# A change to a kernel

A Trainium2 kernel in raw Bass. Each change is traced through the code before it is run; then its result is given, and at the end why.

## The inputs

From the reference program:

~~~python
D_MODEL = 2048
BATCH = 1
SEQ = 512
DEPTH = 1
PLE_DIM = 256
MLA_HEADS = 8
QK_NOPE = 128
QK_ROPE = 64
V_HEAD = 128
Q_LORA = 512
KV_LORA = 256
ROPE_THETA = 10000.0
Q_BLOCK = 128
SGU_GROUPS = 8
SGU_GROUP_DIM = 128
CHUNK = 128
MLA_WIDTH = MLA_HEADS * V_HEAD
SGU_WIDTH = SGU_GROUPS * SGU_GROUP_DIM
MIX_WIDTH = MLA_WIDTH + SGU_WIDTH
OFF_CKV = Q_LORA
OFF_KR = Q_LORA + KV_LORA
OFF_U = OFF_KR + QK_ROPE
OFF_V = OFF_U + SGU_WIDTH
IN_COLS = OFF_V + SGU_WIDTH
PEER_HEADS = 8
PEER_KEYS = 128
PEER_QDIM = 256
PEER_TOPK = 16
N_EXPERTS = PEER_KEYS * PEER_KEYS
EPS = 1e-6
kernel_name = "hymba_mla_sgu_peer_ple_block"
_drawn_inputs = setup_inputs
def setup_inputs(seed: int = 0) -> dict:
    key = jax.random.key(seed)
    ks = iter(jax.random.split(key, 40))
    def nrm(shape, scale):
        return jax.random.normal(next(ks), shape, dtype=jnp.float32) * scale
    def gain(shape):
        return 1.0 + nrm(shape, 0.02)
    L = DEPTH
    x = nrm((BATCH, SEQ, D_MODEL), 1.0)
    p = nrm((DEPTH, BATCH, SEQ, PLE_DIM), 1.0)
    positions = (jax.random.randint(next(ks), (BATCH, 1), 0, 4096, dtype=jnp.int32)
                 + jnp.arange(SEQ, dtype=jnp.int32)[None, :])
    return {
        "x": x,
        "p": p,
        "positions": positions,
        "g_mix": gain((L, D_MODEL)),
        "w_in": nrm((L, D_MODEL, IN_COLS), D_MODEL ** -0.5),
        "g_cq": gain((L, Q_LORA)),
        "w_uq": nrm((L, Q_LORA, MLA_HEADS * (QK_NOPE + QK_ROPE)), Q_LORA ** -0.5),
        "g_ckv": gain((L, KV_LORA)),
        "w_ukv": nrm((L, KV_LORA, MLA_HEADS * (QK_NOPE + V_HEAD)), KV_LORA ** -0.5),
        "g_ln_sgu": gain((L, SGU_GROUPS, SGU_GROUP_DIM)),
        "b_ln_sgu": nrm((L, SGU_GROUPS, SGU_GROUP_DIM), 0.02),
        "w_sgu": nrm((L, SGU_GROUPS, CHUNK, CHUNK), CHUNK ** -0.5),
        "b_sgu": gain((L, SGU_GROUPS, CHUNK)),
        "g_out_attn": gain((L, MLA_WIDTH)),
        "g_out_sgu": gain((L, SGU_WIDTH)),
        "w_out": nrm((L, MIX_WIDTH, D_MODEL), MIX_WIDTH ** -0.5),
        "g_ffn": gain((L, D_MODEL)),
        "w_peer_q": nrm((L, D_MODEL, PEER_HEADS * PEER_QDIM), D_MODEL ** -0.5),
        "peer_k1": nrm((L, PEER_HEADS, PEER_KEYS, PEER_QDIM // 2), (PEER_QDIM // 2) ** -0.5),
        "peer_k2": nrm((L, PEER_HEADS, PEER_KEYS, PEER_QDIM // 2), (PEER_QDIM // 2) ** -0.5),
        "peer_u": nrm((L, N_EXPERTS, D_MODEL), D_MODEL ** -0.5),
        "peer_v": nrm((L, N_EXPERTS, D_MODEL), PEER_HEADS ** -0.5),
        "g_ple": gain((L, D_MODEL)),
        "w_ple_gate": nrm((L, D_MODEL, D_MODEL), D_MODEL ** -0.5),
        "w_ple_proj": nrm((L, PLE_DIM, D_MODEL), PLE_DIM ** -0.5),
        "g_final": gain((D_MODEL,)),
    }
def setup_inputs(seed=0):
    import zlib
    import numpy as np
    out = dict(_drawn_inputs(seed))
    spreads = {}
    factors = {'g_cq': 3.633,
     'g_ckv': 2.765,
     'g_ln_sgu': 23.554,
     'b_ln_sgu': 25.01,
     'b_sgu': 16.718,
     'g_out_attn': 10.805,
     'g_out_sgu': 11.006,
     'g_ffn': 10.756,
     'g_ple': 64.0,
     'g_final': 7.494}
    for name, (base, spread) in spreads.items():
        noise = np.random.default_rng([zlib.crc32(name.encode()), seed]).standard_normal(out[name].shape)
        drawn = base * np.exp(spread * noise) if base else spread * noise
        out[name] = __import__('jax').numpy.asarray(drawn.astype(out[name].dtype))
    for name, factor in factors.items():
        out[name] = (out[name] * factor).astype(out[name].dtype)
    return out
~~~

## The kernel

This version passes the check below. Parts that the changes do not touch are left out, as marked.

~~~python
import math
import concourse.bass as bass
from concourse import mybir
from contextlib import ExitStack, contextmanager
P = 128
T = 512
NT = T // P
D = 2048
KD = D // P
HEADS = 8
ROPE_D = 64
QL, KVL = 512, 256
KQ, KKV = QL // P, KVL // P
SGU_TILES = 8
# ... lines 15 to 27 stand in the diff
BACK = [0, 1, 2, 3]
WIDE = 2048 // GROUP
HEAD_U = 4
ROUTE_U = HEAD_U * HEADS
ADDS_FIRST = 164
FIRST_PICK, LAST_PICK = ROUTE_U + 4, KEYS - GROUP - 2
U_PICKS, LATE = 64, 4
FIRST_SLOT = 2
def u_step(c):
    if c > KEYS - GROUP:
        return 2 * (U_PICKS - LATE) + min(c - KEYS + GROUP, 2 * LATE)
# ... lines 39 to 42 left out
ROW_AT, ROW_USED, ROW_TURN = [], [], []
# ... lines 44 to 88 left out
class Steps:
    def __init__(self, eng, sem):
        self.eng, self.sem, self.base, self.k = eng, sem, 0, 0
    def did(self, ins):
        ins.then_inc(self.sem, 1)
        self.k += 1
    def settle(self):
        self.eng.wait_ge(self.sem, self.base + self.k)
# ... lines 97 to 104 left out
def trunk_layer(nc, a, stream, out, gates_dram, pre_dram):
    F, R, U32, I32 = mybir.dt.float32, mybir.dt.float32r, mybir.dt.uint32, mybir.dt.int32
    ACT = mybir.ActivationFunctionType
    ALU = mybir.AluOpType
    AX = mybir.AxisListType.X
    base = (nc.sbuf_base + 31) // 32 * 32
    KB = 1024
    def at(name, shape, dt, offset):
        return nc.alloc_sbuf_tensor_at(name, [P] + shape, dt, offset=base + offset)
    H0, A0, RING0, W0, M0, C0 = 0, 32 * KB, 96 * KB, 144 * KB, 176 * KB, 192 * KB
    hT = at("hT", [KD, T], F, H0)
# ... lines 116 to 143 left out
    actH = [at(f"actH{i}", [GROUP, TA], R, ACT_AT[i]) for i in range(2)]
    actL = [at(f"actL{i}", [GROUP, TA], R, ACT_AT[i] + 12 * KB) for i in range(2)]
    rows = [at(f"rows{i}", [2, D], F, o) for i, o in enumerate((W0, W0 + 16 * KB, W0 + 32 * KB, A0, A0 + 16 * KB))]
    gain_row = at("gain_row", [D], F, W0 + 24 * KB)
    b_rep = at("b_rep", [KD, P], F, W0 + 16 * KB)
    b_early = at("b_early", [KD, T], F, A0)
    b_acc = at("b_acc", [KD, P], F, A0 + 48 * KB)
# ... lines 151 to 180 left out
    tmp = [at(f"tmp{i}", [T], F, C0 + 2 * KB * i) for i in range(2)]
    sq = [at(f"sq{i}", [T], F, C0 + (4 + 2 * i) * KB) for i in range(2)]
    gates_r = at("gates_r", [NT, P], F, C0)
    idx_d = at("idx_d", [NTD, P], U32, C0 + 2 * KB)
    idx_s = at("idx_s", [P], U32, C0 + 2 * KB + 1536)
    pre_in = [at(f"pre_in{i}", [TD], F, C0 + 2 * KB * i) for i in range(2)]
    gate_in = [at(f"gate_in{i}", [TD], F, C0 + 4 * KB + 1536 * i) for i in range(2)]
    ut = [at(f"ut{i}", [TD], F, C0 + 7 * KB + 1536 * i) for i in range(2)]
    ssum = at("ssum", [T], F, C0 + 8 * KB)
    rstd = at("rstd", [T], F, C0 + 10 * KB)
# ... lines 191 to 200 stand in the diff
    pick_w = at("pick_w", [P], F, C0 + 13 * KB + 512)
    ones = at("ones", [P], F, C0 + 14 * KB)
    gains = at("gains", [NGAINS], F, C0 + 14 * KB + 512)
    smax = at("smax", [32], F, C0 + 14 * KB + 864)
    nbias = at("nbias", [32], F, C0 + 14 * KB + 992)
    rsum = at("rsum", [32], F, C0 + 14 * KB + 1120)
    rinv = at("rinv", [32], F, C0 + 14 * KB + 1248)
    idx_e = at("idx_e", [P], U32, C0 + 14 * KB + 864)
    held = at("held", [1], F, C0 + 14 * KB + 1376)
    rtok = at("rtok", [NT], F, C0 + 14 * KB + 1408)
    tok_base = at("tok_base", [NT], F, C0 + 14 * KB + 1440)
    zeros = at("zeros", [256], F, H0 + 31 * KB)
    ctx = ExitStack()
    with ctx:
        ps = ctx.enter_context(nc.psum_tensor("ps", [P, 8, 512], F))
        def sem(name):
            return ctx.enter_context(nc.semaphore(name))
# ... lines 218 to 248 left out
        keys_loaded = sem("keys_loaded")
        pq_copied, ps_done, tops_done, gate_sub, gate_exp, routed = (
            sem("pq_copied"), sem("ps_done"), sem("tops_done"), sem("gate_sub"), sem("gate_exp"), sem("routed"))
        zeros_set = sem("zeros_set")
        gates_zeroed = [sem(f"gates_zeroed{i}") for i in range(2)]
        gates_added = [sem(f"gates_added{i}") for i in range(2)]
        gates_loaded = [sem(f"gates_loaded{i}") for i in range(2)]
        gelu_done, act_gated, act_whi, act_wlo, h_acc, h_seeded = (
            sem("gelu_done"), sem("act_gated"), sem("act_whi"), sem("act_wlo"), sem("h_acc"), sem("h_seeded"))
        gain_row_loaded, tok_done_h, tok_copied, a_tok_ready = (
            sem("gain_row_loaded"), sem("tok_done_h"), sem("tok_copied"), sem("a_tok_ready"))
# ... lines 260 to 267 stand in the diff
        sig_done, h_gated = sem("sig_done"), sem("h_gated")
        row_summed, row_mean, row_root, row_diag, row_spread = (
            sem("row_summed"), sem("row_mean"), sem("row_root"), sem("row_diag"), sem("row_spread"))
        out_ready, out_stored = sem("out_ready"), sem("out_stored")
        block = ctx.enter_context(nc.Block())
        a_tok = ps[:, 0:4, :].rearrange("p b (c d) -> p (b c) d", c=4)
        def rstd_of(name):
            return {"cq": rstdL, "ckv": rstdL, "sgu": rstdB}.get(name, rstd)
        def head_rows(h):
            return slice(64 * (h % 2), 64 * (h % 2) + 64)
        def gain(name, k):
# ... lines 279 to 291 left out
        def _(sp):
            def load(n, src, parity):
# ... lines 294 to 298 left out
                sp.dma_start(raw[parity][:, :], src).then_inc(raw_loaded[parity], 16)
            sp.dma_start(raw[0][:, 0:1024], stream["v"][0, :, 0:1024]).then_inc(first_loaded, 16)
            sp.dma_start(gains[:, :], a["gains"]).then_inc(gains_loaded, 16)
            for i in range(8):
                sp.dma_start(hT[:, 2 * i:2 * i + 2, :], a["x"][:, 2 * i:2 * i + 2, :]).then_inc(x_loaded[i], 16)
# ... lines 304 to 334 left out
            for c in range(KEYS - GROUP, KEYS):
                load(nu + c, stream["pu"][c, :, :], c % 2)
                if c == KEYS - GROUP:
                    for b in range(2):
                        sp.wait_ge(gates_added[b], 16 * NTD * TOPK * HEADS // 2)
                    sp.wait_ge(b_loaded, 32 * SETS)
# ... lines 341 to 370 left out
            for j in range(2):
                load(S0["proj"] + j, stream["proj"][j, :, :], j)
            with sp.Fori(0, 8) as i:
                for j in range(2):
                    load(S0["gate"] + 2 * i + j, stream["gate"][2 * i + j, :, :], j)
            for half in range(2):
                t = slice(256 * half, 256 * half + 256)
                for i in range(4):
                    sp.wait_ge(out_ready, 16 * half + 4 * i + 4)
                    sp.dma_start(out[:, 4 * i:4 * i + 4, t], hT[:, 4 * i:4 * i + 4, t]).then_inc(out_stored, 16)
            sp.wait_ge(out_stored, 16 * 8)
# ... lines 382 to 387 stand in the diff
                                    base=0, pattern=[[-1, P]], channel_multiplier=1).then_inc(causal_built, 1)
            for dst, src in ((ident[:, :], a["consts"][:, 0:128]), (iota[:, :], a["consts"][:, 128:128 + TOPK])):
                pool.dma_start(dst, src).then_inc(consts_loaded, 16)
            pool.dma_start(tok_base[:, :], a["consts"][:, 386:390]).then_inc(consts_loaded, 16)
            pool.wait_ge(act_lo, 8)
            pool.dma_start(wsT[:, :, :], a["ws"]).then_inc(rows_loaded, 16)
            pool.dma_start(sgu_rows[:, :, :, :].rearrange("p a b c -> p (a b c)"),
                           a["rows"].partition_broadcast(P)).then_inc(rows_loaded, 16)
            pool.wait_ge(rows_loaded, 32)
            nc.gpsimd.affine_select(out=wsT[:, :, :], in_=wsT[:, :, :], compare_op=ALU.is_ge, fill=0.0,
                                    base=0, pattern=[[0, 8], [1, P]], channel_multiplier=-1).then_inc(ws_masked, 1)
# ... lines 399 to 405 left out
            fills = -(-KEYS * TD // 2048)
            for i in range(fills):
                if i >= 2:
                    pool.wait_ge(gates_zeroed[i % 2], 16 * (i // 2))
                w = min(2048, KEYS * TD - 2048 * i)
                pool.dma_start(blank[:, 2048 * i:2048 * i + w].rearrange("p (a b) -> p a b", b=256),
                               zeros[:, :].unsqueeze(1).to_broadcast([P, w // 256, 256])).then_inc(gates_zeroed[i % 2], 16)
# ... lines 413 to 420 left out
            for i in (3, 0, 1, 2):
                if i == 0:
                    pool.wait_ge(score_done, HEADS * NT)
                pool.dma_start(hT[:, 4 * i:4 * i + 4, :], a["x"][:, 4 * i:4 * i + 4, :]).then_inc(x_again, 16)
# ... lines 425 to 429 left out
            def add_gates(n):
                h, r = divmod(n, NTD * TOPK)
                t, k = divmod(r, TOPK)
                if r == 0:
                    pool.wait_ge(routed, h + 1)
                    if h >= 1:
                        pool.wait_ge(gates_added[(h - 1) % 2], 16 * NTD * TOPK * ((h + 1) // 2))
                c = h * TOPK + k
                m = min(P, TD - t * P)
                pool.indirect_dma_start(
                    out=gates_flat, out_offset=bass.IndirectOffsetOnAxis(ap=idx_d[0:m, t, c:c + 1], axis=0),
                    in_=gates_r[0:m, t, c:c + 1], in_offset=None, compute_op=ALU.add).then_inc(gates_added[h % 2], 16)
# ... lines 442 to 445 left out
            def ids_of(j):
                return idx_s[:, j:j + 1] if j < A_PICKS else idx_b[:, j - A_PICKS:j - A_PICKS + 1]
# ... lines 448 to 453 left out
            def gather_u(j):
                if j == U_PICKS:
                    pool.wait_ge(b_tok_ready, 1)
                if j == A_PICKS:
                    pool.wait_ge(b_loaded, 32 * SETS)
# ... lines 459 to 469 left out
            def apply_gates(c, b):
                pool.wait_ge(pre_loaded[b], (c - b) * 8 + 16)
                pool.wait_ge(gates_loaded[b], (c - b) * 8 + 16)
                nc.gpsimd.tensor_tensor(pre_in[b][:, :], pre_in[b][:, :], gate_in[b][:, :], ALU.mult).then_inc(act_gated, 1)
            for j in range(U_PICKS - LATE + 1):
                gather(j)
                if j >= 1:
                    for n in range(added, min(added + 4, HEADS * NTD * TOPK)):
                        add_gates(n)
                        added = n + 1
            assert added == HEADS * NTD * TOPK
# ... lines 481 to 497 left out
        def _(act):
# ... lines 499 to 509 left out
            def square(name, k, src):
# ... lines 511 to 513 left out
                A(sq[k0(k) % 2][:, :], src, ACT.Square).then_inc(sq_ready, 1)
            def root(name):
                act.wait_ge(mean_ready, NORMS[name] + 1)
                dst = rstd_of(name)
                A(dst[:, :], dst[:, :], ACT.Sqrt).then_inc(root_ready, 1)
# ... lines 519 to 521 left out
            def gain_hi(name, k):
                A(aH[:, k, :], hT[:, k, :], ACT.Copy, scale=gain(name, k)).then_inc(act_hi, 1)
# ... lines 524 to 540 left out
            for k in range(2):
                square("mix", k, hT[:, k, :])
                first_hi_of(8 + k)
            act.wait_ge(consts_loaded, 48)
            A(identR[:, :], ident[:, :], ACT.Copy)
            act.wait_ge(causal_built, 1)
            A(causalR[:, :], rstd[:, 0:P], ACT.Copy).then_inc(consts_ready, 1)
            hi(2, 0, CUM[0])
            for k in range(2, 8):
                square("mix", k, hT[:, k, :])
                first_hi_of(8 + k)
            for k in range(8, KD):
                square("mix", k, hT[:, k, :])
# ... lines 554 to 610 left out
            for s in range(2):
                n = S0["ukv"] + s
                hi(n + 1, (n + 1) % 2, CUM[n - 1])
                for m in range(8):
                    act.wait_ge(tile_done, CUM[n - 1] + m + 1)
                    dst = kT[:, m, :] if s == 0 else vA[:, m % 4, 512 * (m // 4):512 * (m // 4) + 512]
                    A(dst, ps[:, 4 + m % 4, :], ACT.Copy).then_inc(kv_copied, 1)
# ... lines 618 to 662 left out
            def mixed_square(i, j):
                act.wait_ge(h_mixed, 2 * i + j + 1)
                act.wait_ge(sq_added, N_SQ["ffn"] - 1 + 2 * i + j)
                A(sq[j][:, :], hT[:, 2 * i + j, :], ACT.Square).then_inc(sq_ready, 1)
# ... lines 667 to 720 left out
            for r in range(4):
                act.wait_ge(b_tok_done, r + 1)
                A(b_early[:, 4 * r:4 * r + 4, TA:T], ps[:, r, :].rearrange("p (a b) -> p a b", a=4), ACT.Copy).then_inc(b_tok_early, 1)
# ... lines 724 to 728 left out
            def weight_hi(c, j, b, src):
                act.wait_ge(act_gated, c + 1)
                A(actH[b][:, j, 0:TD], src[:, :], ACT.Copy).then_inc(act_whi, 1)
            u_beat(ROUTE_U, 0, nu + ROUTE_U, 0)
            gate_exps(HEADS - 1)
            for r in range(4):
                act.wait_ge(tok_done_h, r + 1)
                A(hT[:, 4 * r:4 * r + 4, TA:T], ps[:, r, :].rearrange("p (a b) -> p a b", a=4), ACT.Copy).then_inc(tok_copied, 1)
            u_beat(ROUTE_U + 1, 1, nu + ROUTE_U + 1, 0)
            def weigh_pick(j):
                act.wait_ge(dot_done, j + 1)
                if j < A_PICKS:
                    d, w, g = dots[:, j:j + 1], pick_w[:, j:j + 1], gates_r[:, NTD, j:j + 1]
                else:
                    i = j - A_PICKS
                    d, w, g = dots_b[:, i:i + 1], pick_wb[:, i:i + 1], gates_b[:, i:i + 1]
                A(d, d, ACT.Gelu_apprx_tanh).then_inc(dot_gelu, 1)
                act.wait_ge(dot_gelu, j + 1)
                if j == A_PICKS:
                    act.wait_ge(b_loaded, 32 * SETS)
                A(w, d, ACT.Copy, scale=g).then_inc(pick_weighed, 1)
# ... lines 750 to 758 stand in the diff
                    act.wait_ge(routed, HEADS)
                if 0 <= c - ROUTE_U - 6 < SETS:
                    bring_set(c - ROUTE_U - 6)
                for o in range(u_step(c), u_step(c + 1)):
                    if o % 2 == 0:
                        weigh_pick(o // 2)
            for c in range(KEYS - GROUP, KEYS):
                u_beat(c, c % 2, nu + c, 0)
                weight_hi(c - KEYS + GROUP, c - KEYS + GROUP, 0, pre_in[c % 2])
                for o in range(u_step(c), u_step(c + 1)):
# ... lines 769 to 771 left out
            def seed(v):
                k = v % KD
                act.wait_ge(h_acc, v - 3)
                A(ps[:, 4 + k % 4, 0:TD], hT[:, k, 0:TD], ACT.Copy).then_inc(h_seeded, 1)
            def unload(v):
# ... lines 777 to 779 left out
                A(hT[:, k, 0:TD], ps[:, 4 + k % 4, 0:TD], ACT.Copy).then_inc(h_acc, 1)
# ... lines 781 to 785 left out
            def v_beat(g, q, b, m, i, tail=False):
                hi(nv + GROUP * g + q + 1, (q + 1) % 2, CUM[m + q - 1] + 4 * GROUP * i)
                turn(KD * g + 2 * q - 1)
                if isinstance(g, int) and (g, q) == (0, 0):
                    gelu(KEYS - 1, 1)
                    store_chunk(KEYS - 1, 1)
                    act.wait_ge(b_tok_early, 4)
                    A(b_tok[:, :, :], b_early[:, :, TA:T], ACT.Copy).then_inc(b_tok_ready, 1)
# ... lines 794 to 804 left out
                        v_beat(2 * i + 1 + b, q, 1 - b, nv + GROUP * (2 * i + 1 + b), 0)
            g = NGROUPS - 1
            for q in range(GROUP):
                v_beat(g, q, 1, nv + GROUP * g, 0, tail=True)
                if q == 1:
                    for r in range(4):
                        act.wait_ge(back_done, r + 1)
                        A(hT[:, 4 * r:4 * r + 4, TA:T], ps[:, BACK[r], :].rearrange("p (a b) -> p a b", a=4),
                          ACT.Copy).then_inc(back_copied, 1)
                    act.wait_ge(back_copied, 4)
                if q == 5:
# ... lines 816 to 822 stand in the diff
                    gain_hi("ple", k)
            act.wait_ge(h_acc, 16 * g + KD)
            square("ple", KD - 1, hT[:, KD - 1, :])
            gain_hi("ple", KD - 1)
            for s in range(2):
                n = S0["proj"] + s
                if s == 1:
                    root("ple")
                hi(n + 1, (n + 1) % 2, CUM[n - 1])
                for m in range(8):
                    act.wait_ge(tile_done, CUM[n - 1] + m + 1)
                    A(projT[:, 8 * s + m, :], ps[:, 4 + m % 4, :], ACT.Copy).then_inc(proj_copied, 1)
            def gate_tile(i, j):
# ... lines 836 to 842 left out
                A(sq[j][:, :], hT[:, 2 * i + j, :], ACT.Square).then_inc(sq_ready, 1)
# ... lines 844 to 850 left out
            for half in range(2):
                t = slice(256 * half, 256 * half + 256)
                for j in range(2):
# ... lines 854 to 858 left out
                    A(sq[j][:, t], hT[:, 14 + j, t], ACT.Square).then_inc(sq_ready, 1)
                row_root_of(2 + half, slice(2 * half, 2 * half + 2))
        @block.vector
        def _(dve):
# ... lines 863 to 866 left out
            def lo(n, parity):
                dve.wait_ge(hi_ready, n + 1)
                src = raw[raw_at(n) if isinstance(n, int) else parity]
                V.tensor_tensor(wL[parity][:, :], src[:, :], wH[parity][:, :].bitcast(F), ALU.subtract).then_inc(lo_ready, 1)
            def add_square(name, k, first=False, par=None):
# ... lines 872 to 878 left out
                else:
                    dve.wait_ge(sq_added, n)
                    V.tensor_tensor(ssum[:, :], ssum[:, :], s[:, :], ALU.add).then_inc(sq_added, 1)
            def mean_of(name, width, bank):
                dst = rstd_of(name)
                dve.wait_ge(sum_done, NORMS[name] + 1)
                V.tensor_scalar(dst[:, :], ps[:, bank, :], 1.0 / width, EPS, ALU.mult, ALU.add).then_inc(mean_ready, 1)
            def row_mean_of(n, width, bank, t):
                dve.wait_ge(row_summed, n)
                V.tensor_scalar(rtok[:, t], ps[:, bank, t], 1.0 / width, EPS, ALU.mult, ALU.add).then_inc(row_mean, 1)
            def row_inverse(n, t, diag=diag):
                dve.wait_ge(row_root, n)
                st.did(V.reciprocal(rtok[:, t], rtok[:, t]))
                st.settle()
                count = t.stop - t.start
                V.tensor_tensor(diag[:, t, :], ident[:, :].unsqueeze(1).to_broadcast([P, count, P]),
                                rtok[:, t].unsqueeze(2).to_broadcast([P, count, P]), ALU.mult).then_inc(row_diag, 1)
            def inverse_root(name, width, bank):
                mean_of(name, width, bank)
                dst = rstd_of(name)
                dve.wait_ge(root_ready, NORMS[name] + 1)
                V.reciprocal(dst[:, :], dst[:, :]).then_inc(rstd_ready, 1)
                dve.wait_ge(rstd_ready, NORMS[name] + 1)
            def gain_lo(name, k):
                dve.wait_ge(act_hi, N_SC[name] + k + 1)
                V.scalar_tensor_tensor(aL[:, k, :], hT[:, k, :], gain(name, k), aH[:, k, :].bitcast(F),
                                       ALU.mult, ALU.subtract).then_inc(act_lo, 1)
# ... lines 906 to 937 left out
            def layer_norm(t):
# ... lines 939 to 941 left out
                st.settle()
                for g in range(8):
                    st.did(V.bn_aggr(ln_mv[:, g, :], ln_stats[:, g, :]))
                st.settle()
# ... lines 946 to 948 left out
                st.settle()
                for g in range(8):
                    v = vtok[:, t, g * P:(g + 1) * P]
                    st.did(V.tensor_scalar(v, v, ln_mv[:, g, 0:1], ln_rstd[:, g:g + 1], ALU.subtract, ALU.mult))
                st.settle()
                v = vtok[:, t, :]
                st.did(V.tensor_tensor(v, v, sgu_rows[:, 1, :, :].rearrange("p a b -> p (a b)"), ALU.mult))
                st.settle()
                V.tensor_tensor(v, v, sgu_rows[:, 2, :, :].rearrange("p a b -> p (a b)"), ALU.add).then_inc(v_ready, 1)
            for j in range(7):
# ... lines 959 to 963 left out
                V.tensor_tensor(cT[:, j, :], ps[:, 6 + j % 2, :], rstd[:, :], ALU.mult).then_inc(c_copied, 1)
                if j < 4:
                    add_square("cq", j, first=j == 0)
            def angle(dst, quarter):
                st.did(V.tensor_scalar(tmp[1][:, :], tmp[0][:, :], 1.0 / (2 * PI), quarter, ALU.mult, ALU.add))
                st.settle()
                st.did(V.tensor_scalar(tmp[1][:, :], tmp[1][:, :], ROUND, None, ALU.add))
                st.settle()
                st.did(V.tensor_scalar(tmp[1][:, :], tmp[1][:, :], ROUND, None, ALU.subtract))
                st.settle()
                src = tmp[0]
                for part in two_pi_parts():
                    st.did(V.scalar_tensor_tensor(dst[:, :], tmp[1][:, :], -part, src[:, :], ALU.mult, ALU.add))
                    st.settle()
                    src = dst
                st.did(V.tensor_scalar(dst[:, :], dst[:, :], quarter * 2 * PI, PI_BELOW, ALU.add, ALU.min))
                st.settle()
                V.tensor_scalar(dst[:, :], dst[:, :], -PI_BELOW, None, ALU.max).then_inc(angle_ready, 1)
            def scale_latent(name, k0, count):
                for k in range(count):
                    V.scalar_tensor_tensor(cT[:, k0 + k, :], cT[:, k0 + k, :], gain(name, k), rstdL[:, :],
                                           ALU.mult, ALU.mult).then_inc(c_scaled, 1)
            for m in range(8):
# ... lines 987 to 994 left out
                if m == 3:
# ... lines 996 to 998 left out
                    st.settle()
                    st.did(V.tensor_scalar(tmp[0][:, :], tmp[0][:, :], freq[:, 0:1], None, ALU.mult))
                    st.settle()
# ... lines 1002 to 1013 left out
                V.tensor_tensor(mixT[:, 8 + m, :], ps[:, 4 + m % 2, :], rstd[:, :], ALU.mult).then_inc(u_scaled, 1)
            for s in range(3):
# ... lines 1016 to 1022 left out
                for g in range(4 * s, 4 * s + 4):
# ... lines 1024 to 1028 left out
                    st.did(V.tensor_tensor(tmp[g % 2][:, :].rearrange("p (c t) -> p c t", c=NT),
                                           ps[:, g % 4, :].rearrange("p (c t) -> p c t", c=NT),
                                           sgu_rows[:, 0, g, :].unsqueeze(1).to_broadcast([P, NT, P]), ALU.add))
                    st.settle()
                    if g == 0:
                        dve.wait_ge(u_gelu, 8)
                    V.tensor_tensor(mixT[:, 8 + g, :], mixT[:, 8 + g, :], tmp[g % 2][:, :], ALU.mult).then_inc(sgu_ready, 1)
# ... lines 1036 to 1038 left out
            def rope(j, src, dst):
                st.did(V.tensor_tensor(tmp[0][:, :], src, cosT[:, :], ALU.mult))
                dve.wait_ge(swap_done, j + 1)
                st.did(V.tensor_tensor(tmp[1][:, :], ps[:, 2 + j % 2, :], sinT[:, :], ALU.mult))
                st.settle()
                V.tensor_tensor(dst, tmp[0][:, :], tmp[1][:, :], ALU.add).then_inc(rope_ready, 1)
# ... lines 1045 to 1067 left out
            def attn_low(h):
                dve.wait_ge(attn_hi, h + 1)
                V.scalar_tensor_tensor(aL[:, h, :], mixT[:, h, :], gain("attn", h), aH[:, h, :].bitcast(F),
                                       ALU.mult, ALU.subtract).then_inc(attn_lo, 1)
            ITEMS = HEADS * NT
            for n in range(ITEMS + 1):
                if n == 8:
                    lo(S0["out"] + 1, 1)
                if n < ITEMS:
                    w = P * (n % NT + 1)
                    dve.wait_ge(score_done, n + 1)
                    st.did(V.reduce_max(smax[:, n:n + 1], ps[:, n % 3, 0:w], AX))
                    st.settle()
                    V.tensor_scalar(nbias[:, n:n + 1], smax[:, n:n + 1], -SCALE, None, ALU.mult).then_inc(nbias_ready, 1)
                if n >= 1:
# ... lines 1083 to 1086 left out
                    st.settle()
                    V.tensor_scalar(prob[m % 2][:, 0:w], prob[m % 2][:, 0:w], rinv[:, m:m + 1], None, ALU.mult).then_inc(p_ready, 1)
# ... lines 1089 to 1092 left out
                if 0 <= n - 9 < SGU_TILES:
                    g = n - 9
                    V.scalar_tensor_tensor(mixT[:, 8 + g, :], mixT[:, 8 + g, :], gain("sgu", g), rstdB[:, :],
                                           ALU.mult, ALU.mult).then_inc(sgu_scaled, 1)
# ... lines 1097 to 1116 left out
            def residual(i, j, split=True):
# ... lines 1118 to 1120 left out
                V.tensor_tensor(tmp[j][:, :], ps[:, 2 + j, :], rstdB[:, :], ALU.mult).then_inc(mix_scaled, 1)
                dve.wait_ge(mix_scaled, 2 * i + j + 1)
                V.tensor_tensor(tmp[j][:, :], tmp[j][:, :], ps[:, j, :], ALU.add).then_inc(mix_summed, 1)
                dve.wait_ge(mix_summed, 2 * i + j + 1)
                V.tensor_tensor(hT[:, 2 * i + j, :], hT[:, 2 * i + j, :], tmp[j][:, :], ALU.add).then_inc(h_mixed, 1)
# ... lines 1126 to 1144 left out
            def key_maxima(h, b, s):
                st.settle()
# ... lines 1147 to 1150 left out
                st.settle()
# ... lines 1152 to 1154 left out
            def key_more(h, b, s):
                st.settle()
# ... lines 1157 to 1161 left out
            def key_indices(h, s):
                st.settle()
# ... lines 1164 to 1170 left out
            def pair_sums(h):
                for t in range(NT):
                    st.did(V.tensor_tensor(cand[:, t, :].rearrange("p (a b) -> p a b", a=TOPK),
                                           top[:, 0, t, :].unsqueeze(2).to_broadcast([P, TOPK, TOPK]),
                                           top[:, 1, t, :].unsqueeze(1).to_broadcast([P, TOPK, TOPK]), ALU.add))
                dve.wait_ge(tops_done, h + 1)
                st.did(V.tensor_copy(top_atf[:, :, :, :], top_at[:, :, :, :]))
            def pair_maxima(h):
                st.settle()
# ... lines 1180 to 1182 left out
                st.settle()
# ... lines 1184 to 1186 left out
            def pair_more(h):
                st.settle()
# ... lines 1189 to 1191 left out
                st.settle()
            def pair_indices(h):
                st.settle()
# ... lines 1195 to 1199 left out
                V.tensor_tensor(gate_e[:, :, :], best[:, :, :], best[:, :, 0:1].to_broadcast([P, NT, TOPK]),
                                ALU.subtract).then_inc(gate_sub, 1)
                st.settle()
                st.did(V.tensor_single_scalar(best_k[:, 0, :, :], best_at[:, :, :], 4, ALU.logical_shift_right))
                st.did(V.tensor_single_scalar(best_k[:, 1, :, :], best_at[:, :, :], 15, ALU.bitwise_and))
                st.settle()
                st.did(V.tensor_copy(best_kf[:, :, :, :], best_k[:, :, :, :]))
                st.settle()
            def index_of(s):
                m3 = match[:, :, :, :].rearrange("p t a b -> p (t a) b")
                st.did(V.tensor_tensor(m3, iota[:, 0:TOPK].unsqueeze(1).to_broadcast([P, NT * TOPK, TOPK]),
                                       best_kf[:, s, :, :].rearrange("p t k -> p (t k)").unsqueeze(2)
                                       .to_broadcast([P, NT * TOPK, TOPK]), ALU.is_equal))
                st.settle()
                st.did(V.tensor_tensor(match[:, :, :, :], match[:, :, :, :],
                                       top_atf[:, s, :, :].unsqueeze(2).to_broadcast([P, NT, TOPK, TOPK]), ALU.mult))
                st.settle()
                st.did(V.tensor_reduce(one_of[:, s, :, :], match[:, :, :, :], AX, ALU.add))
                st.settle()
            def route_head(h):
                index_of(1)
                expert = one_of[:, 0, :, :]
                st.did(V.scalar_tensor_tensor(expert, expert, float(KEYS), one_of[:, 1, :, :], ALU.mult, ALU.add))
                st.settle()
                st.did(V.tensor_copy(idx_s[:, bass.ts(h, TOPK)], one_of[:, 0, NTD, :]))
                st.did(V.tensor_copy(idx_e[:, bass.ts(h, TOPK)], one_of[:, 0, NTD - 1, :]))
                st.did(V.scalar_tensor_tensor(idx_d[:, :, bass.ts(h, TOPK)], one_of[:, 0, 0:NTD, :], float(TD),
                                              tok_base[:, 0:NTD].unsqueeze(2).to_broadcast([P, NTD, TOPK]), ALU.mult, ALU.add))
                dve.wait_ge(gate_exp, h + 1)
                st.did(V.reduce_sum(gate_sum[:, :], gate_e[:, :, :], AX))
                st.settle()
                st.did(V.reciprocal(gate_inv[:, :], gate_sum[:, :]))
                st.settle()
                V.tensor_tensor(gates_r[:, :, bass.ts(h, TOPK)], gate_e[:, :, :],
                                gate_inv[:, :].unsqueeze(2).to_broadcast([P, NT, TOPK]), ALU.mult).then_inc(routed, 1)
                dve.wait_ge(routed, h + 1)
            def scale_chunk(uc, b, tiles):
                dve.wait_ge(tile_done, tiles)
                if not (isinstance(uc, int) and uc < 2):
# ... lines 1239 to 1252 stand in the diff
                uc = HEAD_U * h
                at_n = lambda j: CUM[m + j] + 2 * HS * i
                if not first:
                    scale_chunk(uc - 1, 1, at_n(-1))
                lo(n + 1, 1)
                if first:
                    inverse_root("ffn", D, 4)
                else:
                    index_of(0)
                lo(n + 2, 0)
# ... lines 1263 to 1290 left out
            scale_chunk(ROUTE_U - 1, 1, CUM[nu + ROUTE_U - 1])
            lo(nu + ROUTE_U + 1, 1)
            index_of(0)
            scale_chunk(ROUTE_U, 0, CUM[nu + ROUTE_U])
            lo(nu + ROUTE_U + 2, 0)
            route_head(HEADS - 1)
            dve.wait_ge(gain_row_loaded, 16)
            dve.wait_ge(tok_copied, 4)
            V.scalar_tensor_tensor(a_tok, hT[:, :, TA:T], rtok[:, NTD:NTD + 1],
                                   gain_row[:, :].rearrange("p (a b) -> p a b", a=KD), ALU.mult, ALU.mult).then_inc(a_tok_ready, 1)
            dve.wait_ge(a_tok_ready, 1)
# ... lines 1302 to 1307 stand in the diff
                else:
                    act_of, d = b_tok[:, :, :], dots_b[:, j - A_PICKS:j - A_PICKS + 1]
                r3 = rows[ROW_AT[j]][:, 0, :].rearrange("p (a b) -> p a b", a=KD)
                V.scalar_tensor_tensor(r3, r3, 1.0, act_of, ALU.mult, ALU.mult, accum_out=d).then_inc(dot_done, 1)
            def add_row(j):
                dve.wait_ge(pick_weighed, j + 1)
                if j >= U_PICKS:
                    dve.wait_ge(v_row_landed[ROW_AT[j] - 3], 16 * ROW_TURN[j])
                if j >= 1:
                    dve.wait_ge(pick_done, j)
                v3 = rows[ROW_AT[j]][:, 1, :].rearrange("p (a b) -> p a b", a=KD)
                if j < A_PICKS:
                    V.scalar_tensor_tensor(hT[:, :, TA:T], v3, pick_w[:, j:j + 1], hT[:, :, TA:T],
                                           ALU.mult, ALU.add).then_inc(pick_done, 1)
                elif j == A_PICKS:
                    V.tensor_scalar(b_acc[:, :, :], v3, pick_wb[:, 0:1], None, ALU.mult).then_inc(pick_done, 1)
                else:
                    V.scalar_tensor_tensor(b_acc[:, :, :], v3, pick_wb[:, j - A_PICKS:j - A_PICKS + 1], b_acc[:, :, :],
                                           ALU.mult, ALU.add).then_inc(pick_done, 1)
# ... lines 1327 to 1331 left out
            def weight_lo(c, j, b, src):
                dve.wait_ge(act_whi, c + 1)
                V.tensor_tensor(actL[b][:, j, 0:TD], src[:, :], actH[b][:, j, 0:TD].bitcast(F), ALU.subtract).then_inc(act_wlo, 1)
            def accumulate(k, tiles):
                dve.wait_ge(tile_done, tiles)
                h = hT[:, k, 0:TD]
                V.tensor_tensor(h, h, ps[:, 4 + k % 4, 0:TD], ALU.add).then_inc(h_acc, 1)
# ... lines 1339 to 1379 left out
                gain_lo("ple", k)
            for q in range(GROUP):
                m = nv + GROUP * g + q
                if q >= 1:
                    accumulate(2 * q - 1, CUM[m - 1])
                lo(m + 1, (q + 1) % 2)
                if q == 6:
                    dve.wait_ge(p_hi, 1)
                    V.tensor_tensor(pL[:, :, :], pRaw[:, :, :], pH[:, :, :].bitcast(F), ALU.subtract).then_inc(p_lo, 1)
                if q == 0:
                    dve.wait_ge(h_acc, 16 * g)
# ... lines 1391 to 1399 stand in the diff
            accumulate(15, CUM[nv + GROUP * NGROUPS - 1])
            square_split(14)
            square_split(15)
            lo(S0["proj"] + 1, 1)
            inverse_root("ple", D, 2)
            lo(S0["gate"], 0)
            dve.wait_ge(proj_copied, 16)
            def gated(i, j, first=False):
                lo(S0["gate"] + 2 * i + j + 1, (j + 1) % 2)
                if isinstance(i, int) and (i, j) == (6, 1):
                    lo(S0["gate"] + 15, 1)
# ... lines 1411 to 1414 left out
                V.tensor_tensor(tmp[j][:, :], ps[:, j, :], rstd[:, :], ALU.mult).then_inc(g_scaled, 1)
                dve.wait_ge(sig_done, m + 1)
                st.did(V.tensor_tensor(tmp[j][:, :], tmp[j][:, :], projT[:, m, :], ALU.mult))
                st.settle()
                V.tensor_tensor(hT[:, m, :], hT[:, m, :], tmp[j][:, :], ALU.add).then_inc(h_gated, 1)
# ... lines 1420 to 1427 left out
            def half_scaled(half, j):
# ... lines 1429 to 1431 left out
                V.tensor_tensor(tmp[j][:, t], ps[:, 2 * half + j, t], rstd[:, t], ALU.mult).then_inc(g_scaled, 1)
            def half_gated(half, j):
# ... lines 1434 to 1436 left out
                st.did(V.tensor_tensor(tmp[j][:, t], tmp[j][:, t], projT[:, 14 + j, t], ALU.mult))
                st.settle()
                V.tensor_tensor(hT[:, 14 + j, t], hT[:, 14 + j, t], tmp[j][:, t], ALU.add).then_inc(h_gated, 1)
            def half_square(half, j):
# ... lines 1441 to 1444 left out
                V.tensor_tensor(ssum[:, t], ssum[:, t], sq[j][:, t], ALU.add).then_inc(sq_added, 1)
            def final(half, tiles):
# ... lines 1447 to 1449 left out
                for k in tiles:
                    V.scalar_tensor_tensor(hT[:, k, t], hT[:, k, t], gain("final", k), ps[:, 7 - half, t],
                                           ALU.mult, ALU.mult).then_inc(out_ready, 1)
# ... lines 1453 to 1473 left out
        def _(pe):
            mm = nc.tensor.matmul
            def three(out, wh, wl, xh, xl, start, stop, skip_group_check=False):
                mm(out, wh, xh, start=start, stop=False, skip_group_check=skip_group_check)
                mm(out, wh, xl, start=False, stop=False, skip_group_check=skip_group_check)
                return mm(out, wl, xh, start=False, stop=stop, skip_group_check=skip_group_check)
            def norm_sum(name, bank):
                pe.wait_ge(sq_added, N_SQ[name] + {"cq": 4, "ckv": 2, "sgu": 8, "attn": 8}.get(name, 16))
                mm(ps[:, bank, :], ones[:, :], ssum[:, :], start=True, stop=True).then_inc(sum_done, 1)
            def row_sums(name, count, bank, t):
                pe.wait_ge(sq_added, N_SQ[name] + count)
                for i in range(t.start, t.stop):
                    ins = mm(ps[:, bank, i:i + 1], ssum[:, i * P:(i + 1) * P], ones[:, 0:1], start=True, stop=True)
                ins.then_inc(row_summed, 1)
            def row_spread_out(n, bank, t, diag=diag):
                pe.wait_ge(row_diag, n)
                mm(ps[:, bank, t.start * P:t.stop * P], ones[:, :], diag[:, t, :].rearrange("p t k -> p (t k)"),
                   start=True, stop=True).then_inc(row_spread, 1)
            def token_rms(n, bank):
                pe.wait_ge(rstd_ready, n)
                for t in range(NT):
                    ins = mm(ps[:, bank, t:t + 1], rstd[:, t * P:(t + 1) * P], ident[:, 0:1], start=True, stop=True)
# ... lines 1496 to 1534 left out
            for i in range(WARM):
                mm(ps[:, 7, 0:P], ones[:, :], ones[:, :], start=True, stop=True)
# ... lines 1537 to 1554 left out
            def spatial(g):
                if g >= 4:
                    pe.wait_ge(sgu_ready, g - 3)
                for c in range(NT):
                    t = slice(c * P, (c + 1) * P)
                    ins = mm(ps[:, g % 4, t], vtok[:, c, g * P:(g + 1) * P], wsT[:, g, :], start=True, stop=True)
                ins.then_inc(mix_done, 1)
            def swap(j, src):
                mm(ps[:, 2 + j % 2, :], perm[:, :], src, start=True, stop=True).then_inc(swap_done, 1)
# ... lines 1564 to 1618 left out
            for n in range(ITEMS + 3):
                if n < ITEMS:
# ... lines 1621 to 1627 left out
                    mm(o, qT[:, h, t], kT[:, h, 0:w], start=True, stop=False)
                    if qt == 0:
                        pe.wait_ge(rope_lo, 2 + h)
                    mm(o, ropeQ[:, h, t], ropeKH[:, 0:w], start=False, stop=False)
                    mm(o, ropeQ[r, h, t], ropeKL[r, 0:w], start=False, stop=False)
                    mm(ps[:, n % 3, t], identR[:, :], causalR[:, :], start=False, stop=True).then_inc(score_done, 1)
                m = n - 2
                if 0 <= m < ITEMS:
# ... lines 1636 to 1638 left out
                    for j in range(m % NT + 1):
                        s = slice(j * P, (j + 1) * P)
                        ins = nc.tensor.transpose(ps[:, 3 + m % 2, s], prob[m % 2][:, s], ident[:, :])
                    ins.then_inc(pt_done, 1)
                m = n - 3
                if 0 <= m < ITEMS:
# ... lines 1645 to 1648 left out
                    for j in range(qt + 1):
                        s = slice(j * P, (j + 1) * P)
                        ins = mm(ps[:, 5 + h % 2, qt * P:(qt + 1) * P], vA[:, j, h * P:(h + 1) * P], probT[m % 2][:, s],
# ... lines 1652 to 1687 left out
            def scores(h, b, s):
# ... lines 1689 to 1696 left out
                for t in range(NT):
                    ts = slice(t * P, (t + 1) * P)
                    ins = mm(ps[:, 2 + 2 * b + s, ts], pqT[b][:, s, ts], keys[:, h, s, :], start=True, stop=True)
                ins.then_inc(ps_done, 1)
            def u_slot(n, parity, uc, j, first=False):
                if not first:
                    pe.wait_ge(chunk_scaled, uc - 1)
                tile(n, parity, 6 + j % 2, t=slice(0, TD))
            HS = 2 + HEAD_U
            def head_slots(h, b, first=False, last=False):
# ... lines 1707 to 1718 left out
                for s in range(1, HEAD_U):
                    if last and s == HEAD_U - 1:
                        pe.wait_ge(rep_ready, 1)
                        pe.wait_ge(pq_copied, 2 * HEADS)
                        pe.wait_ge(tops_done, HEADS - 1)
                        for k in range(KD):
                            ins = nc.tensor.transpose(ps[:, k // 4, (k % 4) * P:(k % 4 + 1) * P], b_rep[:, k, :], ident[:, :])
                            if k % 4 == 3:
                                ins.then_inc(b_tok_done, 1)
# ... lines 1728 to 1736 left out
            for k in range(KD):
                if k % 4 == 0:
                    pe.wait_ge(b_tok_early, k // 4 + 1)
                ins = nc.tensor.transpose(ps[:, k // 4, (k % 4) * P:(k % 4 + 1) * P], hT[:, k, TA:T], ident[:, :])
# ... lines 1741 to 1746 left out
            def v_slot(n, parity, g, q, b, first=False):
                seeded = 0 < g < NGROUPS - 1
                pe.wait_ge(lo_ready, n + 1)
                for m in range(2):
# ... lines 1751 to 1760 left out
                    for c in range(GROUP):
# ... lines 1762 to 1764 left out
                        ins = three(ps[:, 4 + k % 4, 0:TD], wH[parity][:, w], wL[parity][:, w], actH[b][:, c, 0:TD], actL[b][:, c, 0:TD],
# ... lines 1766 to 1771 left out
                for b in range(2):
                    for q in range(GROUP):
                        g = 2 * i + 1 + b
                        v_slot(nv + GROUP * g + q, q % 2, g, q, 1 - b)
            for q in range(GROUP):
                v_slot(nv + GROUP * (NGROUPS - 1) + q, q % 2, NGROUPS - 1, q, 1)
                if q == 0:
                    pe.wait_ge(pick_done, PICKS)
                    for k in range(KD):
                        ins = nc.tensor.transpose(ps[:, BACK[k // 4], (k % 4) * P:(k % 4 + 1) * P], hT[:, k, TA:T], ident[:, :])
# ... lines 1782 to 1791 stand in the diff
                n = S0["proj"] + s
                pe.wait_ge(lo_ready, n + 1)
                for m in range(8):
                    if s == 0 and m < 4:
                        pe.wait_ge(h_acc, 16 * NGROUPS - 3 + m)
                    else:
                        pe.wait_ge(proj_copied, 8 * s + m - 3)
                    for k in range(2):
                        w = slice(k * 1024 + m * P, k * 1024 + (m + 1) * P)
                        ins = three(ps[:, 4 + m % 4, :], wH[s][:, w], wL[s][:, w], pH[:, k, :], pL[:, k, :], k == 0, k == 1)
                    ins.then_inc(tile_done, 1)
                if s == 0:
                    pe.wait_ge(back_copied, 4)
# ... lines 1805 to 1830 left out
def kernel(**inputs):
# ... lines 1832 to 1888 left out
    gates = nc.dram_tensor("gates", (KEYS * KEYS, TD), mybir.dt.float32, kind="Internal").ap()
    out = nc.dram_tensor("out", (P, KD, T), mybir.dt.float32, kind="ExternalOutput").ap()
    pre = nc.dram_tensor("pre", (KEYS, P, TD), mybir.dt.float32, kind="Internal").ap()
# ... lines 1892 to 1894 left out
~~~

## The check

Each version is built for the chip and then run in the instruction-level simulator with its race detector on. The run must end, and the outputs must be finite and agree with the reference within bounds. A version can fail by a data race, a semaphore race, a deadlock, NaN or inf, wrong values, a read of memory that it has not written, or a refusal by the build. The simulator fills memory that was never written with NaN and refuses most reads of bytes that still belong to an earlier tile. The race detector takes semaphore waits and drains, with what follows from them, as order. Queue order serves between TensorE's matmuls and transposes, except in the row-tile case below; on another engine it does not order a compute instruction's write after an earlier compute instruction's read, whatever the distance. It also counts as data races, when nothing orders them, two engines on one PSUM bank and 32-partition quadrant, reads included; two matmuls from different row tiles of one tiling mode into one bank and quadrant; and two Pool instructions in which different Q7 cores both read or both write the same 16 partitions, the cores being counted from each operand's start partition. A wait on an engine's compute instruction covers its earlier compute instructions. Most reads of SBUF or PSUM bytes last written under another tensor's name are refused, padding included.

## Change 1, to the kernel above

~~~diff
--- before.py
+++ after.py
@@ -15,13 +15,14 @@
 TOPK = 16
 KEYS = 128
 EPS = 1e-6
-BT = 32
+BT = 42
 TA = T - P
 TD = TA - BT
 NTD = NT - 1
 SETS = P // BT
 A_PICKS = HEADS * TOPK
-B_PICKS = A_PICKS // SETS
+B_PICKS = -(-A_PICKS // SETS)
+SPAN = SETS * BT
 PICKS = A_PICKS + B_PICKS
 GROUP = 8
 NGROUPS = KEYS // GROUP
@@ -191,10 +192,10 @@
     ident = at("ident", [P], F, C0 + 12 * KB)
     iota = at("iota", [TOPK], F, C0 + 12 * KB + 512)
     idx_b = at("idx_b", [B_PICKS], U32, C0 + 12 * KB + 576)
-    gates_b = at("gates_b", [B_PICKS], F, C0 + 14 * KB + 1472)
-    dots_b = at("dots_b", [B_PICKS], F, C0 + 12 * KB + 704)
-    pick_wb = at("pick_wb", [B_PICKS], F, C0 + 14 * KB + 1600)
-    sel = at("sel", [BT], F, C0 + 14 * KB + 1728)
+    gates_b = at("gates_b", [B_PICKS], F, C0 + 12 * KB + 768)
+    dots_b = at("dots_b", [B_PICKS], F, C0 + 14 * KB + 1472)
+    pick_wb = at("pick_wb", [B_PICKS], F, C0 + 14 * KB + 1664)
+    sel = at("sel", [BT], F, C0 + 14 * KB + 864)
     identR = at("identR", [P], R, C0 + 13 * KB)
     causalR = at("causalR", [P], R, C0 + 13 * KB + 512)
     dots = at("dots", [P], F, C0 + 13 * KB)
@@ -260,8 +261,8 @@
         row_landed = [sem(f"row_landed{i}") for i in range(5)]
         v_row_landed = [sem(f"v_row_landed{i}") for i in range(2)]
         dot_done, dot_gelu, pick_weighed, pick_done = sem("dot_done"), sem("dot_gelu"), sem("pick_weighed"), sem("pick_done")
-        b_loaded, rep_ready, b_tok_done, b_tok_early, b_tok_ready = (
-            sem("b_loaded"), sem("rep_ready"), sem("b_tok_done"), sem("b_tok_early"), sem("b_tok_ready"))
+        b_cleared, b_loaded, rep_ready, b_tok_done, b_tok_early, b_tok_ready = (
+            sem("b_cleared"), sem("b_loaded"), sem("rep_ready"), sem("b_tok_done"), sem("b_tok_early"), sem("b_tok_ready"))
         sel_ready, b_sum_done, b_added = sem("sel_ready"), sem("b_sum_done"), sem("b_added")
         back_done, back_copied = sem("back_done"), sem("back_copied")
         p_loaded, p_hi, p_lo, proj_copied = sem("p_loaded"), sem("p_hi"), sem("p_lo"), sem("proj_copied")
@@ -382,6 +383,8 @@
         @block.gpsimd
         def _(pool):
             nc.gpsimd.memset(ones[:, :], 1.0).then_inc(ones_ready, 1)
+            nc.gpsimd.memset(idx_b[:, :], 0).then_inc(b_cleared, 1)
+            nc.gpsimd.memset(gates_b[:, :], 0.0).then_inc(b_cleared, 1)
             nc.gpsimd.memset(rstd[:, 0:P], 0.0).then_inc(pool_step, 1)
             pool.wait_ge(pool_step, 1)
             nc.gpsimd.affine_select(out=rstd[:, 0:P], in_=rstd[:, 0:P], compare_op=ALU.is_ge, fill=-1e30,
@@ -750,9 +753,12 @@
             at_b = TD - (NTD - 1) * P
             def bring_set(i):
                 dst = slice(i * BT, (i + 1) * BT)
-                src = slice(i * B_PICKS, (i + 1) * B_PICKS)
-                act.dma_start(idx_b[dst, :], idx_e[at_b:P, src]).then_inc(b_loaded, 16)
-                act.dma_start(gates_b[dst, :], gates_r[at_b:P, NTD - 1, src]).then_inc(b_loaded, 16)
+                src = slice(i * B_PICKS, min((i + 1) * B_PICKS, A_PICKS))
+                n = src.stop - src.start
+                if i == 0:
+                    act.wait_ge(b_cleared, 2)
+                act.dma_start(idx_b[dst, 0:n], idx_e[at_b:P, src]).then_inc(b_loaded, 16)
+                act.dma_start(gates_b[dst, 0:n], gates_r[at_b:P, NTD - 1, src]).then_inc(b_loaded, 16)
             for c in range(ROUTE_U + 2, KEYS - GROUP):
                 u_beat(c, c % 2, nu + c, 0)
                 if c == ROUTE_U + 6:
@@ -816,7 +822,7 @@
                     act.wait_ge(p_loaded, 16)
                     A(pH[:, :, :], pRaw[:, :, :], ACT.Copy).then_inc(p_hi, 1)
                 if q == 2:
-                    act.wait_ge(b_added, 1)
+                    act.wait_ge(b_added, 2)
                 for k in ((), (), (0, 1, 2, 3, 4))[q] if q < 3 else (2 * q - 1, 2 * q):
                     act.wait_ge(h_acc, 16 * g + k + 1)
                     square("ple", k, hT[:, k, :])
@@ -1239,14 +1245,14 @@
                     dve.wait_ge(pre_stored[b], (uc - b) * 8)
                 V.tensor_tensor(ut[b][:, :], ps[:, 6 + b, 0:TD], rstd[:, 0:TD], ALU.mult).then_inc(chunk_scaled, 1)
             def spread_tokens():
-                r4 = b_rep[:, :, :].rearrange("p k (r t) -> p k r t", t=BT)
+                r4 = b_rep[:, :, 0:SPAN].rearrange("p k (r t) -> p k r t", t=BT)
+                if SPAN < P:
+                    st.did(V.tensor_scalar(b_rep[:, :, SPAN:P], hT[:, :, TD:TD + P - SPAN], 0.0, None, ALU.mult))
                 st.did(V.tensor_tensor(r4, hT[:, :, TD:TA].unsqueeze(2).to_broadcast([P, KD, SETS, BT]),
                                        gains[:, GAINS["ffn"]:GAINS["ffn"] + KD].unsqueeze(2).unsqueeze(3)
                                        .to_broadcast([P, KD, SETS, BT]), ALU.mult))
-                V.tensor_reduce(sel[:, :], ident[:, :].rearrange("p (r t) -> p t r", t=BT), AX, ALU.add).then_inc(sel_ready, 1)
-                st.settle()
-                r3 = b_rep[:, :, :].rearrange("p k (r t) -> p (k r) t", t=BT)
-                V.tensor_tensor(r3, r3, rstd[:, TD:TA].unsqueeze(1).to_broadcast([P, KD * SETS, BT]), ALU.mult).then_inc(rep_ready, 1)
+                st.settle()
+                V.tensor_tensor(r4, r4, rstd[:, TD:TA].unsqueeze(1).unsqueeze(2).to_broadcast([P, KD, SETS, BT]), ALU.mult).then_inc(rep_ready, 1)
             HS = 2 + HEAD_U
             def retrieve(h, b, i, m, first=False):
                 n = S0["head"] + HS * h
@@ -1302,6 +1308,8 @@
             def dot(j):
                 dve.wait_ge(row_landed[ROW_AT[j]], 16 * ROW_TURN[j])
                 if j == A_PICKS:
+                    dve.wait_ge(b_loaded, 32 * SETS)
+                    V.tensor_reduce(sel[:, :], ident[:, 0:SPAN].rearrange("p (r t) -> p t r", t=BT), AX, ALU.add).then_inc(sel_ready, 1)
                     dve.wait_ge(b_tok_ready, 1)
                 if j < A_PICKS:
                     act_of, d = a_tok, dots[:, j:j + 1]
@@ -1391,9 +1399,11 @@
                 elif q >= 2:
                     if q == 2:
                         dve.wait_ge(b_sum_done, 1)
-                        V.tensor_tensor(hT[:, :, TD:TA], hT[:, :, TD:TA],
-                                        ps[:, BACK[0], 0:KD * BT].rearrange("p (k t) -> p k t", t=BT), ALU.add).then_inc(b_added, 1)
-                        dve.wait_ge(b_added, 1)
+                        for r in range(2):
+                            ks = slice(8 * r, 8 * r + 8)
+                            V.tensor_tensor(hT[:, ks, TD:TA], hT[:, ks, TD:TA],
+                                            ps[:, BACK[r], 0:8 * BT].rearrange("p (k t) -> p k t", t=BT), ALU.add).then_inc(b_added, 1)
+                        dve.wait_ge(b_added, 2)
                     for k in range(0 if q == 2 else 2 * q - 2, 2 * q):
                         square_split(k)
                 accumulate(2 * q, CUM[m - 1] + 1)
@@ -1782,10 +1792,10 @@
                         if k % 4 == 3:
                             ins.then_inc(back_done, 1)
                 if q == 1:
-                    pe.wait_ge(back_copied, 1)
+                    pe.wait_ge(back_copied, 2)
                     pe.wait_ge(sel_ready, 1)
                     for k in range(KD):
-                        ins = mm(ps[:, BACK[0], k * BT:(k + 1) * BT], b_acc[:, k, :], sel[:, :], start=True, stop=True)
+                        ins = mm(ps[:, BACK[k // 8], k % 8 * BT:(k % 8 + 1) * BT], b_acc[:, k, :], sel[:, :], start=True, stop=True)
                     ins.then_inc(b_sum_done, 1)
             pe.wait_ge(p_lo, 1)
             for s in range(2):
~~~

### Trace

1. The hunks, in order.
- Constants: BT 32→42, so TA=384, TD 352→342, SETS 4→3, B_PICKS 32→43, SPAN=126, PICKS 160→171, at_b 96→86.
- Layout: `idx_b` grows; `gates_b`, `dots_b`, `pick_wb` and `sel` move; `sel` now lies at C0+14K+864.
- New semaphore `b_cleared`.
- Pool: memsets of `idx_b` and `gates_b`.
- ACT `bring_set`: clipped source slice, wait `b_cleared` 2.
- ACT: `b_added` wait 1→2.
- DVE `spread_tokens`: `b_rep[:, :, 0:SPAN]`, zero tail, 4-D multiply by `rstd`; the `sel` reduce leaves.
- DVE `dot`: the `sel` reduce arrives at j == A_PICKS, behind `b_loaded`.
- DVE: the add into `hT[:, :, TD:TA]` splits over banks BACK[0], BACK[1].
- PE: wait `back_copied` 2; `sel` matmuls spread over two banks.

2. Do the moved tensors overlap? Each of 43 elements is 172 bytes. In the 12K block: `iota` 512..576, `idx_b` 576..748, `gates_b` 768..940, below `identR` at 1024. In the 14K block: `tok_base` ends at 1456, `dots_b` 1472..1644, `pick_wb` 1664..1836; the old layout ended at 1728+128=1856. `sel` takes 864..1032, over `smax`, `nbias` and `idx_e` (864..1376). Lines 116 to 143 and 151 to 180 are left out; the printed tensors clash only at `sel`.

3. Is the write of `sel` ordered after the readers of `idx_e`? The readers are the `bring_set` DMAs from `idx_e[at_b:P, src]`. Three sets, two DMAs each, 16 each: `b_loaded` ends at 96. `dve.wait_ge(b_loaded, 32 * SETS)` waits for 96, the full count, directly before the reduce. DVE's own write of `idx_e` was settled in `route_head`. All 128 partitions × 42 columns of `sel` are written under that name, and PE reads after `pe.wait_ge(sel_ready, 1)`. `b_loaded` 96 arrives at c = 40, long before pick 128. That closes it.

4. The `bring_set` slices. i=0: dst 0:42, src 0:43. i=1: dst 42:84, src 43:86. i=2: dst 84:126, src 86:128, n=42. The source `at_b:P` is 86:128, 42 partitions, equal to dst. Unwritten by DMA: column 42 of partitions 84..125 and partitions 126, 127. Pool's memsets cover them with index 0 and gate 0, and `act.wait_ge(b_cleared, 2)` waits for both before the first DMA is issued. Readers of those bytes wait for `b_loaded` 96, which follows. Padded picks gather expert 0 and get weight gelu(d)·0.

5. The memsets' neighbours on Pool: `memset(ones)`, `memset(idx_b)`, `memset(gates_b)`, `memset(rstd[:, 0:P])`. All start at partition 0 over 128 partitions, so core k writes partitions 16k..16k+15 in each; no two cores share a group. The tensors are disjoint. `b_cleared` has one waiter, at its total 2.

6. `spread_tokens`. The tail `b_rep[:, :, 126:128]` is `hT[:, :, 342:344]` × 0.0, finite, so zero. It is disjoint from `r4`, whose columns are 0:126 split 3×42. `st.settle()` covers both writes before the multiply by `rstd[:, 342:384]`, broadcast [P,16,3,42]: three free dims, as in the passing line above it. `rep_ready` sits on the last instruction and covers the tail write. PE transposes the whole `b_rep[:, k, :]`, all written. Partitions 126, 127 of `b_tok` are zero, so their dots are zero. The removed `sel` reduce carried no wait.

7. The sum over sets. `ident[:, 0:126]` as "p t r" gives sel[p, t] = 1 where p = 42r+t, and zero rows for 126, 127. `b_acc` there is row × 0. For k=0: bank 0, columns 0:42; k=7: bank 0, 294:336; k=8: bank 1, 0:42; k=15: bank 1, 294:336. 336 ≤ 512, fp32, each with start and stop. A later start clears bits, not data, as the Trainium skill's page "PSUM — Partial Sum Buffer" states, so earlier columns survive. Banks 0 and 1 were read by ACT's back copies r=0 and 1; `back_copied` 2 closes both. DVE reads `ps[:, BACK[r], 0:336]` after `b_sum_done`, for k 8r..8r+7, matching. ACT's `b_added` 2 is the total of two DVE increments. ACT's copies of banks 2 and 3 are other banks.

8. Tensors sized by TD. 342 fp32 is 1368 bytes, below the 1536 stride of `gate_in` and `ut`. TD is even, which keeps the float32r operands `actH[b][:, c, 0:TD]` at an even width. `fills` = ceil(128·342/2048) = ceil(43776/2048) = 22; the last i=21 has w = 43776−43008 = 768 = 3×256, so the rearrange divides. Each `gates_zeroed` ends at 11×16; the wait that follows lies in lines 413 to 420, left out.

9. The gate scatter. `m = min(P, TD - t * P)` gives 128, 128, 86. The index is expert·342 + `tok_base`; the largest is 16383·342+341 = 5,603,327, below 2^24 and inside (16384, 342). Whether `tok_base` depends on TD is set in `kernel`, lines left out; t·128+p would not. The wait `16 * NTD * TOPK * HEADS // 2` does not change.

10. Does the pick schedule absorb 11 more picks? PICKS goes to 171 while `U_PICKS, LATE = 64, 4`, `FIRST_PICK, LAST_PICK` and `ADDS_FIRST = 164` stay. Picks from 64 on run in the V phase: 107 instead of 96. The V phase has 16 groups × 8 = 128 beats, and `pe.wait_ge(pick_done, PICKS)` comes at q=0 of the last group, so 120 beats precede it. At one pick a beat 107 fit. The tables `ROW_AT`, `ROW_TURN` and the step function are built in lines 39 to 88, left out; the printed uses are written over PICKS and j. `ADDS_FIRST` plus 4 per trip over j=1..60 covers 404 ≥ 384 adds, unaffected by BT.

11. Engine operands with odd start partitions. Partitions 42, 84 and 86 occur only in DMA patterns (`idx_b[dst, 0:n]`, `idx_e[at_b:P, src]`, `idx_d[0:m, ...]`). The compute instructions added all start at partition 0. The DMAs move 172- or 168-byte runs inside their tensors' rows, same dtype on both sides, from the ACT queue.

12. Weighing. No printed line yields a race, an unwritten read or a wrong count. The riskiest new access is the write of `sel` over the bytes of `idx_e`, closed by `dve.wait_ge(b_loaded, 32 * SETS)`; next is the padding of `idx_b` and `gates_b`, closed by `act.wait_ge(b_cleared, 2)`. The residual doubt lies in the left-out pick schedule and in the occupants of C0+12K+832..940. On the printed lines the version is expected to pass.

Verdict before the run: it passes the check (chance of passing: 70 in 100).

### Result

The version passed the check. It also gave the right result on a Trainium2 chip.

## Why change 1 passed

A near version read memory that it had not written, or went out of bounds:

~~~text
RuntimeError: Attempt to read data for sbuf tensor idx_b_144 (id: 101) accessed memory that's potentially conflicting with
  - idx_b_clear_145 (line 114, 
~~~

From that version to this one:

~~~diff
--- before.py
+++ after.py
@@ -193,5 +193,4 @@
     iota = at("iota", [TOPK], F, C0 + 12 * KB + 512)
     idx_b = at("idx_b", [B_PICKS], U32, C0 + 12 * KB + 576)
-    idx_b_clear = at("idx_b_clear", [B_PICKS], F, C0 + 12 * KB + 576)
     gates_b = at("gates_b", [B_PICKS], F, C0 + 12 * KB + 768)
     dots_b = at("dots_b", [B_PICKS], F, C0 + 14 * KB + 1472)
@@ -385,5 +384,5 @@
         def _(pool):
             nc.gpsimd.memset(ones[:, :], 1.0).then_inc(ones_ready, 1)
-            nc.gpsimd.memset(idx_b_clear[:, :], 0.0).then_inc(b_cleared, 1)
+            nc.gpsimd.memset(idx_b[:, :], 0).then_inc(b_cleared, 1)
             nc.gpsimd.memset(gates_b[:, :], 0.0).then_inc(b_cleared, 1)
             nc.gpsimd.memset(rstd[:, 0:P], 0.0).then_inc(pool_step, 1)
~~~

With BT=42 there are 3 sets, and 128 picks no longer divide evenly: B_PICKS is 43, the third set brings 42 columns, and the sets fill partitions 0..125. The `bring_set` DMAs therefore leave column 42 of partitions 84..125 and all of partitions 126 and 127 of `idx_b` untouched, 42 + 86 = 128 elements. `ids_of` hands Pool `idx_b[:, j - A_PICKS:j - A_PICKS + 1]` over all 128 partitions, so those elements are read as gather indices.

`nc.gpsimd.memset(idx_b[:, :], 0)` writes them under the name that is read, and `act.wait_ge(b_cleared, 2)` puts it before the first DMA. The zeroed `gates_b` gives the padded picks weight zero.

The near version cleared the same bytes, C0 + 12 KB + 576, through the F alias `idx_b_clear`. The padding was then last written under another name, and the message names the pair: a read of `idx_b_144` conflicting with `idx_b_clear_145`. The rule is the check's: most reads of SBUF or PSUM bytes last written under another tensor's name are refused, padding included. The reading instruction is not printed; it is likely the indirect gather. Float 0.0 and uint32 0 have the same bits, so the alias would likely be harmless on a chip (not run). With BT=32 the four sets wrote every element, so no clear was needed.

The trace in hindsight. The forecast was right. Step 4 decided it: it found the elements that no DMA writes and closed them with Pool's memsets and `act.wait_ge(b_cleared, 2)`, though it did not state that the memset must use the name `idx_b`, which the near version shows to matter. Step 12 ranked this second, behind `sel`. Step 10's "At one pick a beat 107 fit" was a guess over left-out tables; step 3's timing of `b_loaded` (the printed lines show only that the last set is issued at c = 40, not when it lands or when pick 128 comes), the fill wait in step 8 and `tok_base` in step 9 also rested on left-out lines. The pass and the chip result settle the pick schedule, `tok_base` and the occupants of C0+12K+832..940 for these inputs.

To carry over. When a changed block size stops dividing the partition or pick count, list the elements that the filling DMAs no longer write and check that they are cleared under the tensor name that is later read, with a wait between the clear and the DMAs.
